# A change to a kernel

A Trainium2 kernel in Tile for eight cores. Each change is traced through the code before it is run; then its result is given, and at the end why.

## The inputs

From the reference program:

~~~python
D_MODEL = 1024
BATCH = 1
SEQ = 512
DEPTH = 2
CHUNK = 64
N_A_LAYERS = DEPTH // 2
N_B_LAYERS = DEPTH - N_A_LAYERS
MIX_WIDTH = D_MODEL
MEM_TOKENS = 256
MEM_HEADS = 4
MEM_WIDTH = D_MODEL // 4
MEM_HEAD_DIM = MEM_WIDTH // MEM_HEADS
A_WIDTH = MIX_WIDTH - MEM_WIDTH
A_HEADS = 4
A_HEAD_DIM = A_WIDTH // A_HEADS
A_CONV = 4
B_HEAD_DIM = 64
B_HEADS = A_WIDTH // B_HEAD_DIM
B_WIDTH = B_HEADS * B_HEAD_DIM
BAND_CHUNKS = 9
BAND = BAND_CHUNKS * CHUNK
KV_PAD = BAND - CHUNK
MAX_REL = 128
REL_SIZE = MAX_REL + CHUNK
D_FF = ((8 * D_MODEL // 3 + 127) // 128) * 128
FFN_CONV = 3
A_IN = 4 * A_WIDTH + 2 * A_HEADS + MEM_WIDTH
B_IN = B_WIDTH + MEM_WIDTH
EPS = 1e-6
kernel_name = "yoco_mlstm_chunkband_memxattn_convffn"
_drawn_inputs = setup_float32
def setup_float32(seed: int = 0) -> dict:
    key = jax.random.key(0)
    ks = jax.random.split(key, 24)
    f32 = jnp.float32
    def nrm(k, shape, scale):
        return jax.random.normal(k, shape, f32) * scale
    gate_b = jnp.concatenate([
        nrm(ks[5], (N_A_LAYERS, A_HEADS), 0.1),
        jnp.linspace(3.0, 6.0, A_HEADS, dtype=f32)[None, :] + nrm(ks[6], (N_A_LAYERS, A_HEADS), 0.1),
    ], axis=-1)
    return {
        "x": nrm(ks[0], (BATCH, SEQ, D_MODEL), 1.0),
        "mem": nrm(ks[1], (BATCH, MEM_TOKENS, D_MODEL), 1.0),
        "norm_mix_g": 1.0 + nrm(ks[2], (DEPTH, D_MODEL), 0.1),
        "norm_ffn_g": 1.0 + nrm(ks[3], (DEPTH, D_MODEL), 0.1),
        "a_w_in": nrm(ks[4], (N_A_LAYERS, D_MODEL, A_IN), D_MODEL ** -0.5),
        "a_gate_b": gate_b,
        "a_conv_w": nrm(ks[7], (N_A_LAYERS, A_CONV, 2 * A_WIDTH), A_CONV ** -0.5),
        "a_conv_b": nrm(ks[8], (N_A_LAYERS, 2 * A_WIDTH), 0.02),
        "a_head_g": 1.0 + nrm(ks[9], (N_A_LAYERS, A_WIDTH), 0.1),
        "a_w_out": nrm(ks[10], (N_A_LAYERS, MIX_WIDTH, D_MODEL), MIX_WIDTH ** -0.5),
        "kv_norm_g": 1.0 + nrm(ks[11], (D_MODEL,), 0.1),
        "w_kv": nrm(ks[12], (D_MODEL, 2 * B_WIDTH), D_MODEL ** -0.5),
        "b_w_in": nrm(ks[13], (N_B_LAYERS, D_MODEL, B_IN), D_MODEL ** -0.5),
        "b_rel_bias": nrm(ks[14], (N_B_LAYERS, B_HEADS, REL_SIZE), 0.5),
        "b_w_out": nrm(ks[15], (N_B_LAYERS, MIX_WIDTH, D_MODEL), MIX_WIDTH ** -0.5),
        "mem_w_kv": nrm(ks[16], (DEPTH, D_MODEL, 2 * MEM_WIDTH), D_MODEL ** -0.5),
        "ffn_w_up": nrm(ks[17], (DEPTH, D_MODEL, 2 * D_FF), D_MODEL ** -0.5),
        "ffn_conv_w": nrm(ks[18], (DEPTH, FFN_CONV, D_FF), FFN_CONV ** -0.5),
        "ffn_conv_b": nrm(ks[19], (DEPTH, D_FF), 0.02),
        "ffn_w_down": nrm(ks[20], (DEPTH, D_FF, D_MODEL), D_FF ** -0.5),
        "final_g": 1.0 + nrm(ks[21], (D_MODEL,), 0.1),
    }
def setup_float32(seed=0):
    import zlib
    import numpy as np
    out = dict(_drawn_inputs(seed))
    spreads = {}
    factors = {'a_conv_b': 7.497, 'kv_norm_g': 2.909, 'ffn_conv_b': 4.31}
    for name, (base, spread) in spreads.items():
        noise = np.random.default_rng([zlib.crc32(name.encode()), seed]).standard_normal(out[name].shape)
        drawn = base * np.exp(spread * noise) if base else spread * noise
        out[name] = __import__('jax').numpy.asarray(drawn.astype(out[name].dtype))
    for name, factor in factors.items():
        out[name] = (out[name] * factor).astype(out[name].dtype)
    return out
def setup_inputs():
    return {k: jnp.asarray(v).astype(jnp.bfloat16) for k, v in setup_float32(0).items()}
~~~

## The kernel

This version passes the check below. Parts that the changes do not touch are left out, as marked.

~~~python
import math
import ml_dtypes
import numpy as np
import concourse.bass as bass
from concourse import mybir
BF = mybir.dt.bfloat16
F32 = mybir.dt.float32
ACT = mybir.ActivationFunctionType
ALU = mybir.AluOpType
AX = mybir.AxisListType
GROUPS = [list(range(8))]
ALL = ("core_a", "core_b", "hbm")
EPS = 1e-6
NEG = -1e30
FT = (128, 128, 96)
FO = (0, 128, 256)
def input_shard_spec():
    return {
        "b_rel_bias": (None, ("core_a", "core_b"), None),
        "ffn_conv_w": (None, None, ALL),
        "ffn_conv_b": (None, ALL),
        "a_head_g": (None, ALL),
    }
# ... lines 24 to 41 left out
def kernel(tc, ins, outs):
# ... lines 43 to 48 left out
    edram = nc.dram_tensor("edram", [2, 640], BF)
    def after(a, b):
        tc.add_manual_dep(a.ins, b.ins.name,
                          mybir.DependencyInfo(mybir.DependencyClass.Sync, mybir.DependencyReason.DATA),
                          reason="load pacing")
    with tc.sbuf_pool(name="sb", bufs=1) as sb, tc.sbuf_pool(name="wk", bufs=2) as wk, \
# ... lines 55 to 59 left out
        def st(shape, dt, name, pool=None, **kw):
            return (pool or where[0]).tile(shape, dt, name=name, **kw)
        def bank(name, dt=F32):
            return psp.tile([128, 512 if dt == F32 else 1024], dt, name=name, tag="ps")
        def act(o, i, f, bias=0.0, scale=1.0, **kw):
            return nc.scalar.activation(o, i, f, bias=bias, scale=scale, **kw)
        def mm(o, l, r, start, stop):
            return nc.tensor.matmul(o, l, r, start=start, stop=stop, skip_group_check=True)
        pending = []
        def ld(o, i, gate=None, paced=False):
            d = nc.sync.dma_start(out=o, in_=i)
            if gate is not None:
                after(d, gate)
            if paced:
                if len(pending) >= 2:
                    after(d, pending[-2])
                pending.append(d)
            return d
        stt = nc.vector.scalar_tensor_tensor
        tt = nc.vector.tensor_tensor
# ... lines 80 to 82 left out
        ident, anti, ones, onesE, tri = (consts[:, i] for i in range(5))
# ... lines 84 to 91 left out
        cols = st([128, 5], F32, "cols", sb)
# ... lines 93 to 97 left out
        epsc = st([128, 1], F32, "epsc", sb)[:]
# ... lines 99 to 101 left out
        zr = st([128, 512], F32, "zr")
        nc.vector.memset(zr[:], 0.0)
        onesf = st([128, 128], F32, "onesf")
# ... lines 105 to 107 left out
        wps = pwp.tile([128, 512], F32, name="wps")
        def warm(n):
            for _ in range(n):
                mm(wps[:], zt[:, 0:128], zt[:], True, True)
        pid = nc.sync.partition_id()
        pr = pid // 2
        half = pid % 2
        aw = ins["a_w_in"][0].rearrange("(k p) n -> p k n", p=128)
        wm = st([128, 8, 64], BF, "wm")
        wgt = st([128, 8, 2], BF, "wgt")
        wq = st([128, 8, 256], BF, "wq")
# ... lines 119 to 121 left out
        crow = st([5, 2, 192], BF, "crow")
        brow = st([1, 2, 192], BF, "brow")
        gb = st([128, 2], BF, "gb")
        ld(wq[:], aw[:, :, bass.ds(pr * 192, 256)])
        for q in range(2):
            ld(crow[0:4, q], ins["a_conv_w"][0, :, bass.ds(q * 768 + pr * 192, 192)])
            ld(brow[:, q], ins["a_conv_b"][:, bass.ds(q * 768 + pr * 192, 192)])
        ld(wgt[:, :, 0:1], aw[:, :, bass.ds(3072 + pr, 1)])
        ld(wgt[:, :, 1:2], aw[:, :, bass.ds(3076 + pr, 1)])
        for q in range(2):
            ld(gb[:, q:q + 1], ins["a_gate_b"][0:1, bass.ds(q * 4 + pr, 1)].to_broadcast([128, 1]))
        ld(wk_[:], aw[:, :, bass.ds(768 + pr * 192, 256)])
        memt = st([128, 2, 1024], BF, "memt")
        ld(memt[:], ins["mem"][0].rearrange("(i p) n -> p i n", p=128))
        wmk = st([128, 8, 128], BF, "wmk")
        wmv = st([128, 8, 64], BF, "wmv")
        for l in range(2):
            mw = ins["mem_w_kv"][l].rearrange("(k p) n -> p k n", p=128)
            ld(wmk[:, :, l * 64:l * 64 + 64], mw[:, :, bass.ds(pr * 64, 64)])
            ld(wmv[:, :, l * 32:l * 32 + 32], mw[:, :, bass.ds(256 + pid * 32, 32)])
        ld(wm[:], aw[:, :, bass.ds(3080 + pr * 64, 64)])
        ld(wv[:], aw[:, :, bass.ds(1536 + pid * 96, 96)])
        ld(wo[:], aw[:, :, bass.ds(2304 + pid * 96, 96)])
        xo = st([64, 1024], BF, "xo")
        ld(xo[:], x_in[bass.ds(pid * 64, 64), :])
        hg = st([96, 1], BF, "hg")
        ld(hg[:], ins["a_head_g"][0].rearrange("(c o) -> c o", o=1))
        etab = st([1, 2, 192], BF, "etab")
        ext = st([1, 2, 640], BF, "ext", sb)
        etf = st([1, 2, 192], F32, "etf")
        ld(etab[:, 0], ins["b_rel_bias"][0, bass.ds(half, 1), :])
# ... lines 153 to 157 left out
        wdn = [None, None]
        def load_up(l, gate=None):
            wup[l] = st([128, 8, 704], BF, f"wup{l}", sb if l == 0 else None)
            uw = ins["ffn_w_up"][l].rearrange("(k p) n -> p k n", p=128)
            for a in range(2):
                ld(wup[l][:, a * 4:a * 4 + 4, 352:704], uw[:, a * 4:a * 4 + 4, bass.ds(2816 + pid * 352, 352)],
                   gate, True)
            for a in range(2):
                ld(wup[l][:, a * 4:a * 4 + 4, 0:352], uw[:, a * 4:a * 4 + 4, bass.ds(pid * 352, 352)], gate, True)
        def load_dn(l, j, gate=None):
            if j == 0:
                wdn[l] = [sb.tile([128, 8, 1024], BF, name=f"wdn{l}{q}", tag=f"wdn{q}") for q in range(3)]
            dw = ins["ffn_w_down"][l].rearrange("(r x) n -> x r n", x=352)
            for r0 in (0, 2, 4, 6):
                ld(wdn[l][j][:FT[j], r0:r0 + 2], dw[FO[j]:FO[j] + FT[j], r0:r0 + 2, :], gate, True)
        ts = nc.vector.tensor_scalar
        tset = st([128, 1], F32, "tset", sb)
# ... lines 175 to 180 left out
        def xsum(i):
            junk = wk.tile([128, 1024], BF, name="junk")
            if i != 1:
                act(junk[:], xt[i][:], ACT.Square, scale=1.0 / 32, accum_out=ssx[:, i:i + 1])
            else:
                stt(junk[:], xt[i][:], 1.0 / 1024, xt[i][:], ALU.mult, ALU.mult, accum_out=ssx[:, i:i + 1])
        def xroot(i):
            act(rx[:, i:i + 1], ssx[:, i:i + 1], ACT.Sqrt, bias=epsc)
        def xtr(i):
            nc.vector.reciprocal(rx[:, i:i + 1], rx[:, i:i + 1])
            xs = wk.tile([128, 1024], BF, name="xs")
            nc.vector.tensor_scalar_mul(xs[:], xt[i][:], rx[:, i:i + 1])
            for k in range(8):
                c = (k % 2) * 512 + i * 128
                nc.tensor.transpose(tp[k // 2][:, c:c + 128], xs[:, k * 128:(k + 1) * 128], ident)
        xsum(0)
        xsum(1)
        xroot(0)
        xsum(2)
        xroot(1)
        gallf = st([128, 8, 6], F32, "gallf", sb)
        ptg = bank("pt", BF)
        for k in range(8):
            nc.tensor.transpose(ptg[:, k * 6:k * 6 + 6], grow[:, k * 128:(k + 1) * 128], ident[0:6, 0:6])
        xtr(0)
        warm(2)
        xsum(3)
        xroot(2)
        xtr(1)
        warm(1)
        nc.vector.tensor_copy(gallf[:], ptg[:, 0:48].rearrange("p (k g) -> p k g", k=8))
        xtr(2)
        xroot(3)
        act(tset[:], epsc, ACT.Exp)
        warm(1)
        xtr(3)
        for k in range(8):
            src = tp[k // 2][:, (k % 2) * 512:(k % 2) * 512 + 512]
            if k in (1, 3, 5):
                act(hT[:, k], src, ACT.Identity, scale=gallf[:, k, 0:1])
            else:
                nc.vector.tensor_scalar_mul(hT[:, k], src, gallf[:, k, 0:1])
        def proj(w, c0, c1, name, src, ps=None, p0=0):
            n = c1 - c0
            ps = bank(name) if ps is None else ps
            for k in range(8):
                mm(ps[p0:p0 + n], w[:, k, c0:c1], src(k), k == 0, k == 7)
            return ps
        hsrc = lambda k: hT[:, k, :]
        qk = []
        xcs = []
        pqs = []
        wqk2 = st([128, 8, 128], BF, "wqk2")
# ... lines 234 to 236 left out
        nc.gpsimd.tensor_scalar_mul(hgh[:], hg[:], 0.5)
        def pq_block(b):
            ps = proj((wq, wk_, wqk2)[b], 0, 128, "pq", hsrc)
            pqs.append(ps)
            if b == 1:
                xcs.append(None)
                return
            xc = st([128, 512], BF, f"xc{b}")
            nc.scalar.copy(xc[:], ps[:])
            xcs.append(xc)
        def conv_dve(b):
            y = st([128, 512], F32, "yc")
            act(y[:], pqs[b][:], ACT.Identity, bias=cbf[:, b:b + 1], scale=cwf[:, b, 3:4])
            for s_ in (1, 2, 3):
                stt(y[:, s_:], pqs[b][:, 0:512 - s_], cwf[:, b, 3 - s_:4 - s_], y[:, s_:], ALU.mult, ALU.add)
            th = wk.tile([128, 512], BF, name="th")
            act(th[:], y[:], ACT.Tanh, scale=0.5)
            z = st([128, 512], BF, f"qk{b}")
            stt(z[:], th[:], 1.0, y[:], ALU.add, ALU.mult)
            qk.append(z)
        def conv_block(b):
            xc = xcs[b]
            py = bank("py")
            for j, s in enumerate((0, 1, 2, 3)):
                mm(py[:, s:], dgw[:, b, 3 - s], xc[:, 0:512 - s], j == 0, False)
            if b < 2:
                mm(py[:], brow[:, b, 0:128], onesr[:], False, True)
            else:
                mm(py[0:64], brow[:, 0, 128:192], onesr[:], False, True)
                mm(py[64:128], brow[:, 1, 128:192], onesr[:], False, True)
            th = wk.tile([128, 512], BF, name="th")
            act(th[:], py[:], ACT.Tanh, scale=0.5)
            if b < 2:
                z = st([128, 512], BF, f"qk{b}")
                stt(z[:], th[:], 1.0, py[:], ALU.add, ALU.mult)
                qk.append(z)
            else:
                for h in range(2):
                    z = st([64, 512], BF, f"qk{b + h}")
                    sl = slice(h * 64, h * 64 + 64)
                    stt(z[:], th[sl], 1.0, py[sl], ALU.add, ALU.mult)
                    qk.append(z)
# ... lines 279 to 289 left out
        act(e1, e1, ACT.Ln, bias=cols[:, 3:4])
        tt(gi, pgv[:, 0], gb[:, 0:1].to_broadcast([128, 4]), ALU.add)
        cwf = st([128, 3, 4], F32, "cwf")
        pt = bank("pt", BF)
        for b, (q, c0, n, p0) in enumerate(((0, 0, 128, 0), (1, 0, 128, 0), (0, 128, 64, 0), (1, 128, 64, 64))):
            bb = min(b, 2)
            nc.tensor.transpose(pt[p0:p0 + n, bb * 4:bb * 4 + 4], crow[0:4, q, c0:c0 + n], ident[0:4, 0:4])
        nc.vector.tensor_copy(cwf[:], pt[:, 0:12].rearrange("p (b t) -> p b t", b=3))
        cbf = st([128, 2], F32, "cbf")
        ptb = bank("ptb", BF)
        nc.tensor.transpose(ptb[:, 0:1], brow[0:1, 1, 0:128], ident[0:1, 0:1])
        nc.vector.tensor_copy(cbf[:, 1:2], ptb[:, 0:1])
        dgw = st([128, 3, 4, 128], BF, "dgw")
        def build_dg(b):
            for t_ in range(4):
                nc.vector.tensor_scalar_mul(dgw[:, b, t_], ident, cwf[:, b, t_:t_ + 1])
        build_dg(0)
        act(tset[:], epsc, ACT.Tanh)
        stt(lf, gf, 0.0, e1, ALU.min, ALU.subtract)
        nc.vector.memset(pl[:, 0:1], 0.0)
        for i in range(1, 4):
            tt(pl[:, i:i + 1], pl[:, i - 1:i], lf[:, i - 1:i], ALU.add)
        pq_block(1)
        conv_block(0)
        pF = bank("pF")
        nc.tensor.matmul(pF[:, 0:4], trif, lf, start=True, stop=False, skip_group_check=True)
        nc.tensor.matmul(pF[:, 0:4], onesf[:], pl, start=False, stop=True, skip_group_check=True)
        Fc = gt[:, 6]
        nc.vector.tensor_copy(Fc, pF[:, 0:4])
        tt(aa, gi, Fc, ALU.subtract)
        acol = gt[:, 7]
        nc.vector.tensor_scalar_add(acol, aa, math.log(0.25 / math.sqrt(192.0)))
        dga = st([128, 4, 128], F32, "dga")
        dgf = st([128, 4, 128], F32, "dgf")
        for dst, col in ((dga, aa), (dgf, Fc)):
            tt(dst[:], identf.unsqueeze(1).to_broadcast([128, 4, 128]), col.unsqueeze(2).to_broadcast([128, 4, 128]),
               ALU.mult)
        pq_block(2)
        qm0 = st([64, 512], BF, "qm0")
        pqm = proj(wm, 0, 64, "pqm", hsrc)
        nc.scalar.mul(qm0[:], pqm[0:64], 0.125)
        pa = bank("pa")
        pfb = bank("pfb")
        nc.tensor.matmul(pa[:], onesf[:], dga[:].rearrange("p i t -> p (i t)"), start=True, stop=True)
        build_dg(2)
        conv_dve(1)
        nc.tensor.matmul(pfb[:], onesf[:], dgf[:].rearrange("p i t -> p (i t)"), start=True, stop=True)
        Mb = st([128, 512], F32, "Mb")
        nc.vector.tensor_tensor_scan(Mb[:], pa[:], zr[:], 0.0, ALU.max, ALU.max)
        nmd = st([128, 4, 128], F32, "nmd")
        tt(nmd[:], tri.unsqueeze(1).to_broadcast([128, 4, 128]), Mb[:].rearrange("p (i t) -> p i t", i=4),
           ALU.subtract)
        em = st([128, 512], F32, "em")
        Dm = [st([128, 512 - 128 * i], BF, f"Dm{i}") for i in range(4)]
        mT = st([128, 8, 256], BF, "mT")
        for i in range(2):
            pt = bank("pt", BF)
            for k in range(8):
                nc.tensor.transpose(pt[:, k * 128:(k + 1) * 128], memt[:, i, k * 128:(k + 1) * 128], ident)
            (nc.vector.tensor_copy if i else nc.scalar.copy)(
                mT[:, :, i * 128:(i + 1) * 128], pt[:].rearrange("p (k t) -> p k t", k=8))
        conv_block(2)
        tt(em[:], pfb[:], Mb[:], ALU.add)
        def dmask(i):
            act(Dm[i][:, 0:128], nmd[:, i], ACT.Exp, bias=acol[:, i:i + 1])
            if i < 3:
                act(Dm[i][:, 128:], Mb[:, 128 * (i + 1):512], ACT.Exp, bias=acol[:, i:i + 1], scale=-1.0)
        dmask(0)
        vt = st([128, 4, 96], BF, "vt")
        og = st([96, 512], BF, "og")
        ogg = st([96, 512], BF, "ogg")
        def vproj():
            pvt = bank("pvt")
            for i in range(4):
                for k in range(8):
                    mm(pvt[:, i * 96:i * 96 + 96], hT[:, k, i * 128:(i + 1) * 128], wv[:, k], k == 0, k == 7)
            nc.scalar.copy(vt[:], pvt[:, 0:384].rearrange("p (i d) -> p i d", i=4))
        def oproj():
            po_ = proj(wo, 0, 96, "po", hsrc)
            act(og[:], po_[0:96], ACT.Tanh, scale=0.5)
            ts(ogg[:], og[:], 1.0, hgh[:], ALU.add, ALU.mult)
        vproj()
        pk = bank("pk")
        for k in range(8):
            mm(pk[:, 0:256], wmk[:, k], mT[:, k], k == 0, k == 7)
        kmT = st([128, 256], BF, "kmT", sb)
        nc.vector.tensor_copy(kmT[:], pk[:, 0:256])
        pv = bank("pv")
        for i in range(2):
            for k in range(8):
                mm(pv[:, i * 64:i * 64 + 64], mT[:, k, i * 128:(i + 1) * 128], wmv[:, k], k == 0, k == 7)
        vm = st([128, 2, 64], BF, "vm", sb)
        nc.vector.tensor_copy(vm[:], pv[:, 0:128].rearrange("p (i d) -> p i d", i=2))
        oproj()
        dmask(1)
        evac_turn = [0]
        class Unit:
            def __init__(self, i, nk, score, vsel, po, r0, r1):
                self.a = (i, nk, score, vsel, po, r0, r1)
            def front(self):
                i, nk, score, vsel, po, r0, r1 = self.a
                ps = bank("psc")
                score(ps)
                nmx = wk.tile([128, 1], F32, name="nmx", bufs=6)
                nc.vector.tensor_reduce(nmx[:], ps[:, 0:nk], op=ALU.max, axis=AX.X, negate=True)
                self.p = wk.tile([128, 512], BF, name="prob", bufs=5)
                sm = wk.tile([128, 1], F32, name="sm", bufs=6)
                act(self.p[:, 0:nk], ps[:, 0:nk], ACT.Exp, bias=nmx[:], accum_out=sm[:])
                rc = wk.tile([128, 1], F32, name="rc", bufs=6)
                nc.vector.reciprocal(rc[:], sm[:])
                self.dg = wk.tile([128, 128], BF, name="dg", bufs=5)
                nc.vector.tensor_scalar_mul(self.dg[:], ident, rc[:])
            def back(self):
                i, nk, score, vsel, po, r0, r1 = self.a
                pt = bank("ptp")
                for b in range(nk // 128):
                    mm(pt[:, b * 128:(b + 1) * 128], self.p[:, b * 128:(b + 1) * 128], self.dg[:], True, True)
                self.pT = wk.tile([128, 512], BF, name="pT", bufs=4)
                evac_turn[0] = (evac_turn[0] + 1) % 3
                (nc.scalar.copy if evac_turn[0] else nc.vector.tensor_copy)(self.pT[:, 0:nk], pt[:, 0:nk])
            def pv(self):
                i, nk, score, vsel, po, r0, r1 = self.a
                nb = nk // 128
                for b in range(nb):
                    mm(po[r0:r1, i * 128:(i + 1) * 128], vsel(b), self.pT[:, b * 128:(b + 1) * 128],
                       b == 0, b == nb - 1)
        def mem_units(q, kk, l, po):
            return [Unit(i, 256, (lambda ps, i=i: mm(ps[:, 0:256], q[:, i * 128:(i + 1) * 128], kk, True, True)),
                         (lambda b: vm[:, b, l * 32:l * 32 + 32]), po, 96, 128) for i in range(4)]
        mix = st([128, 2, 512], BF, "mix", sb)
        pmo = bank("pmo")
        mu = mem_units(qm0, kmT[0:64], 0, pmo)
        pnum = bank("pnum")
        pden = bank("pden")
        sds = []
        def s_block(i):
            n = 512 - 128 * i
            sl = slice(i * 128, (i + 1) * 128)
            ps = bank("pS")
            mm(ps[:, 0:n], qk[1][:, sl], qk[0][:, i * 128:], True, False)
            mm(ps[:, 0:n], qk[3][:, sl], qk[2][:, i * 128:], False, True)
            sd = wk.tile([128, 512], BF, name="sd", bufs=4)
            tt(sd[:, 0:n], ps[:, 0:n], Dm[i][:], ALU.mult)
            sds.append(sd)
        def n_block(i):
            n = 512 - 128 * i
            mm(pden[:, i * 128:], ones, sds[i][:, 0:n], i == 0, i == 3)
            mm(pnum[0:96, i * 128:], vt[:, i], sds[i][:, 0:n], i == 0, i == 3)
        dmx = st([128, 512], F32, "dmx")
        sqn = st([96, 512], BF, "sqn")
        def head_out(a):
            c = slice(a * 256, a * 256 + 256)
            act(sqn[:, c], pnum[0:96, c], ACT.Square)
            act(dmx[:, c], pden[:, c], ACT.Square, scale=math.sqrt(EPS / 2))
            stt(dmx[:, c], dmx[:, c], 1e-36, em[:, c], ALU.max, ALU.max)
            tt(mix[0:96, 0, c], pnum[0:96, c], ogg[:, c], ALU.mult)
        def head_v(a, pss):
            c = slice(a * 256, a * 256 + 256)
            mm(pss[:, c], onesE[0:96], sqn[:, c], True, True)
            stt(mix[:, 1, c], pss[:, c], 1.0 / 192, dmx[:, c], ALU.mult, ALU.add)
        mu[0].front()
        s_block(0)
        mu[1].front()
        dmask(2)
        dmask(3)
        act(em[:], em[:], ACT.Exp, bias=cols[:, 4:5], scale=-2.0)
        s_block(1)
        mu[0].back()
        mu[2].front()
        s_block(2)
        n_block(0)
        mu[1].back()
        mu[3].front()
        s_block(3)
        mu[0].pv()
        n_block(1)
        mu[2].back()
        mu[1].pv()
        n_block(2)
        n_block(3)
        mu[3].back()
        head_out(0)
        pss = bank("pss")
        mu[2].pv()
        head_v(0, pss)
        mu[3].pv()
        head_out(1)
        act(tset[:], epsc, ACT.Sqrt)
        head_v(1, pss)
        nc.scalar.copy(mix[96:128, 0], pmo[96:128])
        xT = st([128, 8, 64], F32, "xT", sb)
        pt = bank("pt", BF)
        for k in range(8):
            nc.tensor.transpose(pt[:, k * 64:(k + 1) * 64], xo[:, k * 128:(k + 1) * 128], ident[0:64, 0:64])
        fpar = st([128, 3, 8], F32, "fpar", sb)
        ptf = bank("ptf", BF)
        for j in range(3):
            nc.tensor.transpose(ptf[0:FT[j], j * 8:j * 8 + 8], frow[:, FO[j]:FO[j] + FT[j]], ident[0:8, 0:8])
        nc.vector.tensor_copy(xT[:], pt[:, 0:512].rearrange("p (k t) -> p k t", k=8))
        for j in range(3):
            nc.vector.tensor_copy(fpar[0:FT[j], j], ptf[0:FT[j], j * 8:j * 8 + 8])
        warm(10)
        nc.vector.memset(ext[:], 0.0)
        nc.vector.tensor_copy(etf[:], etab[:])
# ... lines 494 to 499 left out
        for r0 in (0, 4):
# ... lines 501 to 506 left out
        early_cm.__exit__(None, None, None)
        late_cm = tc.sbuf_pool(name="late", bufs=1, reuse_waits="tile")
        where[0] = late_cm.__enter__()
        mixr = st([128, 8, 2, 64], BF, "mixr", sb)
# ... lines 511 to 526 left out
        def norm(xin, gi_, name, wm_=8):
            ps = bank("pn")
            xg = []
            for a in range(2):
                sq = wk.tile([128, 4, 64], BF, name="sqx")
                act(sq[:], xin[a], ACT.Square, scale=1.0 / 32)
                for k in range(4):
                    mm(ps[:, 0:64], ones, sq[:, k], a == 0 and k == 0, a == 1 and k == 3)
                if gi_ is None:
                    xg.append(xin[a])
                else:
                    t = wk.tile([128, 4, 64], F32, name="xg")
                    tt(t[:], xin[a], gallf[:, a * 4:a * 4 + 4, gi_:gi_ + 1].to_broadcast([128, 4, 64]), ALU.mult)
                    xg.append(t[:])
            warm(wm_)
            r = wk.tile([128, 64], F32, name="rn")
            act(r[:], ps[:, 0:64], ACT.Sqrt, bias=epsc)
            act(tset[:], epsc, ACT.Tanh)
            nc.vector.reciprocal(r[:], r[:])
            res = []
            for a in range(2):
                h = st([128, 4, 64], BF, f"{name}{a}")
                tt(h[:], xg[a], r[:].unsqueeze(1).to_broadcast([128, 4, 64]), ALU.mult)
                res.append(h)
            return res
        def allgather(h, name):
            res = [st([128, 4, 512], BF, f"{name}{a}", tag=f"ag{a}", bufs=2) for a in range(2)]
            with tc.collective(replica_groups=GROUPS, shared_outs=[g[:] for g in res], sems=2) as cc:
                incs = [cc.remote_dma_broadcast_einops(res[a][:], h[a][:], remote_sem=cc.sems[a],
                                                       repeat="R p k t -> S p k (R t)") for a in range(2)]
                for a in range(2):
                    cc.wait_inc(cc.sems[a], incs[a], acquire=[res[a][:]])
            return lambda k: res[k // 4][:, k % 4, :]
        def addres(ps, xin, name):
            o = st([128, 4, 64], F32, name)
            tt(o[:], ps[:, 0:256].rearrange("p (k t) -> p k t", k=4), xin, ALU.add)
            return o[:]
        def outproj(w, m, xin, name):
            pd = [bank("pout") for _ in range(2)]
            for a, rs in ((0, range(4)), (1, range(4)), (0, range(4, 8)), (1, range(4, 8))):
                for r in rs:
                    for c in range(4):
                        mm(pd[a][:, c * 64:c * 64 + 64], w[:, r, (a * 4 + c) * 128:(a * 4 + c + 1) * 128], m(r),
                           r == 0 and c == 0, r == 7)
            return [addres(pd[a], xin[a], f"{name}{a}") for a in range(2)]
        def ffn(l, xin, gi_, name, in_window, after_send):
# ... lines 573 to 578 left out
            def up(dst, j, off, ks):
                if dst[j] is None:
                    dst[j] = bank("pup")
                for k in ks:
                    m_ = mm(dst[j][0:FT[j]], w[:, k, off + FO[j]:off + FO[j] + FT[j]], src(k), k == 0, k == 7)
                return m_
# ... lines 585 to 595 left out
            with tc.collective(replica_groups=GROUPS, shared_outs=[g[:] for g in ar_], sems=3) as cc:
                incs = []
                ys, zs = [], []
                def conv(j):
                    n = FT[j]
                    y = wk.tile([128, 512], F32, name="y")
                    act(y[:n], pgs[j][:n], ACT.Identity, bias=fpar[:n, j, 6 + l:7 + l],
                        scale=fpar[:n, j, l * 3 + 2:l * 3 + 3])
                    for s in (1, 2):
                        stt(y[:n, s:], pgs[j][:n, 0:512 - s], fpar[:n, j, l * 3 + 2 - s:l * 3 + 3 - s], y[:n, s:],
                            ALU.mult, ALU.add)
                    ys.append(y)
                def silu(j):
                    n = FT[j]
                    th = wk.tile([128, 512], BF, name="th")
                    act(th[:n], ys[j][:n], ACT.Tanh, scale=0.5)
                    z = wk.tile([128, 512], BF, name="z", bufs=3)
                    stt(z[:n], th[:n], 1.0, ys[j][:n], ALU.add, ALU.mult)
                    zs.append(z)
                def send(j):
                    n = FT[j]
                    a_ = st([n, 512], BF, f"a{name}{j}")
                    stt(a_[:], pus[j][:n], 0.5, zs[j][:n], ALU.mult, ALU.mult)
                    incs.append(cc.remote_dma_broadcast_einops(ar_[j][:], a_[:], remote_sem=cc.sems[j],
                                                               rearrange="R p (S t) -> S p R t"))
# ... lines 621 to 635 left out
            def down(a, j):
                for r in range(8):
                    for c in range(4):
                        mm(pd[a][:, c * 64:c * 64 + 64],
                           wdn[l][j][:FT[j], r, (a * 4 + c) * 128:(a * 4 + c + 1) * 128], ar_[j][:, r],
                           not seen[a], j == 2 and r == 7)
                        seen[a] = True
# ... lines 643 to 653 left out
        w1q = st([128, 8, 128], BF, "w1q")
        w1k = st([128, 8, 128], BF, "w1k")
        w1v = st([128, 8, 96], BF, "w1v")
        w1m = st([128, 8, 64], BF, "w1m")
        bias = [st([128, 512], BF, f"bias{h}") for h in range(2)]
        wout1_ = [None]
        def window0(gate):
# ... lines 661 to 668 left out
            ld(w1m[:], bw[:, :, bass.ds(768 + pr * 64, 64)], gate, True)
            ld(w1q[:, :, 0:64], bw[:, :, bass.ds(own, 64)], gate, True)
            ld(w1q[:, :, 64:128], bw[:, :, bass.ds(pr * 192 + 128, 64)], gate, True)
            ld(w1k[:, :, 0:64], kw[:, :, bass.ds(own, 64)], gate, True)
            ld(w1k[:, :, 64:128], kw[:, :, bass.ds(pr * 192 + 128, 64)], gate, True)
            ld(w1v[:, :, 0:64], kw[:, :, bass.ds(own + 768, 64)], gate, True)
            ld(w1v[:, :, 64:96], kw[:, :, bass.ds(pr * 192 + half * 32 + 896, 32)], gate, True)
            wout1 = wout1_[0] = st([128, 8, 1024], BF, "wout1", sb, tag="wout")
            ow = ins["b_w_out"][0]
            ov = ow[0:768, :].rearrange("(q x) n -> x q n", x=192)
            w1o = wout1[:].rearrange("p (q h) n -> p q h n", h=2)
            for h in range(2):
                ld(w1o[0:64, :, h], ov[h * 64:h * 64 + 64], gate, True)
                ld(w1o[64:96, :, h], ov[128 + h * 32:160 + h * 32], gate, True)
            ld(wout1[96:128], ow[768:1024, :].rearrange("(r p) n -> p r n", p=32), gate, True)
            load_up(1, gate)
        def fold1():
            for k in range(8):
                nc.vector.tensor_scalar_mul(w1m[:, k], w1m[:, k], gallf[:, k, 1:2])
                nc.vector.tensor_scalar_mul(w1q[:, k], w1q[:, k], gallf[:, k, 1:2])
            for k in range(8):
                nc.vector.tensor_scalar_mul(w1k[:, k], w1k[:, k], gallf[:, k, 4:5])
                nc.vector.tensor_scalar_mul(w1v[:, k], w1v[:, k], gallf[:, k, 4:5])
        x2 = ffn(0, x1, 2, "f0", window0, fold1)
        y1 = norm(x2, None, "y1")
        src = allgather(y1, "agy")
        pq = bank("pq1")
        pk = bank("pk1")
        pqm = bank("pqm")
        for ks in (range(4), range(4, 8)):
            for k in ks:
                mm(pqm[64:128], w1m[:, k], src(k), k == 0, k == 7)
            for k in ks:
                gate1 = mm(pq[:], w1q[:, k], src(k), k == 0, k == 7)
            for k in ks:
                mm(pk[:], w1k[:, k], src(k), k == 0, k == 7)
        qm1 = st([128, 512], BF, "qm1")
        nc.scalar.mul(qm1[64:128], pqm[64:128], 0.125)
        load_dn(1, 0, gate1)
        load_dn(1, 1, gate1)
        load_dn(1, 2, gate1)
        po1 = bank("po1")
        mu = mem_units(qm1[64:128], kmT[64:128], 1, po1)
        mu[0].front()
        mu[1].front()
        qT = [st([64, 512], BF, f"qT{h}") for h in range(2)]
        kT = [st([64, 512], BF, f"kT{h}") for h in range(2)]
        nc.scalar.mul(qT[0][:], pq[0:64], 0.125)
        nc.vector.tensor_scalar_mul(qT[1][:], pq[64:128], 0.125)
        nc.scalar.copy(kT[0][:], pk[0:64])
        nc.vector.tensor_copy(kT[1][:], pk[64:128])
        pvt = bank("pvt")
        for i in range(4):
            for k in range(8):
                mm(pvt[:, i * 96:i * 96 + 96], src(k)[:, i * 128:(i + 1) * 128], w1v[:, k], k == 0, k == 7)
        v1 = st([128, 4, 96], BF, "v1")
        nc.scalar.copy(v1[:], pvt[:, 0:384].rearrange("p (i d) -> p i d", i=4))
        def band(h, i):
            nk = 128 * (i + 1)
            def score(ps):
                mm(ps[:, 0:nk], qT[h][:, i * 128:(i + 1) * 128], kT[h][:, 0:nk], True, False)
                mm(ps[:, 0:nk], anti, bias[h][:, 512 - nk:512], False, True)
            c0, c1 = (0, 64) if h == 0 else (64, 96)
            return Unit(i, nk, score, (lambda b: v1[:, b, c0:c1]), po1, c0, c1)
        units = mu + [band(h, i) for i in (3, 2, 1, 0) for h in range(2)]
        nf, nb, npv = 2, 0, 0
        while npv < len(units):
            if nf < len(units):
                units[nf].front()
                nf += 1
            if nb < len(units) and nb < nf - 3 or nf == len(units) and nb < nf:
                units[nb].back()
                nb += 1
            if npv < nb - 1 or nb == len(units):
                units[npv].pv()
                npv += 1
        mix1 = st([128, 512], BF, "mix1")
        nc.vector.tensor_copy(mix1[:, 256:512], po1[:, 256:512])
        nc.scalar.copy(mix1[:, 0:256], po1[:, 0:256])
        act(tset[:], epsc, ACT.Sqrt)
        warm(8)
        mixr1 = st([128, 8, 64], BF, "mixr1")
        with tc.collective(replica_groups=GROUPS, shared_outs=[mixr1[:]], sems=1) as cc:
            (s,) = cc.sems
            n = cc.remote_dma_broadcast_einops(mixr1[:], mix1[:], remote_sem=s, rearrange="R p (S t) -> S p R t")
            cc.wait_inc(s, n, acquire=[mixr1[:]])
        x3 = outproj(wout1_[0], lambda r: mixr1[:, r], x2, "x3")
        def window1(gate):
            pass
        x4 = ffn(1, x3, 3, "f1", window1, lambda: None)
        hf = norm(x4, 5, "hf", 0)
        pt = bank("pt", BF)
# ... lines 761 to 772 left out
~~~

## The check

Each version is built for the chip and then run in the instruction-level simulator with its race detector on. The run must end, and the outputs must be finite and agree with the reference within bounds. A version can fail by a data race, a semaphore race, a deadlock, NaN or inf, wrong values, a read of memory that it has not written, or a refusal by the build. The simulator fills memory that was never written with NaN and refuses most reads of bytes that still belong to an earlier tile. Tile gives a tile its slot at its first write; tiles of one tag take their slots in the order in which the code first writes them, while other ready work may be reordered; a deadlock over slots is found when the kernel is built. The race detector takes semaphore waits and drains, with what follows from them, as order. Queue order serves between TensorE's matmuls and transposes, except in the row-tile case below; on another engine it does not order a compute instruction's write after an earlier compute instruction's read, whatever the distance. It also counts as data races, when nothing orders them, two engines on one PSUM bank and 32-partition quadrant, reads included; two matmuls from different row tiles of one tiling mode into one bank and quadrant; and two Pool instructions in which different Q7 cores both read or both write the same 16 partitions, the cores being counted from each operand's start partition. A wait on an engine's compute instruction covers its earlier compute instructions. Most reads of SBUF or PSUM bytes last written under another tensor's name are refused, padding included.

## Change 1, to the kernel above

~~~diff
--- before.py
+++ after.py
@@ -122,6 +122,8 @@
         crow = st([5, 2, 192], BF, "crow")
         brow = st([1, 2, 192], BF, "brow")
         gb = st([128, 2], BF, "gb")
+        memt = st([128, 2, 1024], BF, "memt")
+        ld(memt[:], ins["mem"][0].rearrange("(i p) n -> p i n", p=128))
         ld(wq[:], aw[:, :, bass.ds(pr * 192, 256)])
         for q in range(2):
             ld(crow[0:4, q], ins["a_conv_w"][0, :, bass.ds(q * 768 + pr * 192, 192)])
@@ -131,8 +133,6 @@
         for q in range(2):
             ld(gb[:, q:q + 1], ins["a_gate_b"][0:1, bass.ds(q * 4 + pr, 1)].to_broadcast([128, 1]))
         ld(wk_[:], aw[:, :, bass.ds(768 + pr * 192, 256)])
-        memt = st([128, 2, 1024], BF, "memt")
-        ld(memt[:], ins["mem"][0].rearrange("(i p) n -> p i n", p=128))
         wmk = st([128, 8, 128], BF, "wmk")
         wmv = st([128, 8, 64], BF, "wmv")
         for l in range(2):
@@ -193,6 +193,16 @@
             for k in range(8):
                 c = (k % 2) * 512 + i * 128
                 nc.tensor.transpose(tp[k // 2][:, c:c + 128], xs[:, k * 128:(k + 1) * 128], ident)
+        mT = st([128, 8, 256], BF, "mT")
+        mps = []
+        def mem_tr(i):
+            pt = bank("pt", BF)
+            for k in range(8):
+                nc.tensor.transpose(pt[:, k * 128:(k + 1) * 128], memt[:, i, k * 128:(k + 1) * 128], ident)
+            mps.append(pt)
+        def mem_evac(i):
+            (nc.vector.tensor_copy if i else nc.scalar.copy)(
+                mT[:, :, i * 128:(i + 1) * 128], mps[i][:].rearrange("p (k t) -> p k t", k=8))
         xsum(0)
         xsum(1)
         xroot(0)
@@ -207,13 +217,14 @@
         xsum(3)
         xroot(2)
         xtr(1)
-        warm(1)
+        mem_tr(0)
         nc.vector.tensor_copy(gallf[:], ptg[:, 0:48].rearrange("p (k g) -> p k g", k=8))
         xtr(2)
         xroot(3)
-        act(tset[:], epsc, ACT.Exp)
-        warm(1)
+        mem_evac(0)
+        mem_tr(1)
         xtr(3)
+        mem_evac(1)
         for k in range(8):
             src = tp[k // 2][:, (k % 2) * 512:(k % 2) * 512 + 512]
             if k in (1, 3, 5):
@@ -227,6 +238,42 @@
                 mm(ps[p0:p0 + n], w[:, k, c0:c1], src(k), k == 0, k == 7)
             return ps
         hsrc = lambda k: hT[:, k, :]
+        evac_turn = [0]
+        class Unit:
+            def __init__(self, i, nk, score, vsel, po, r0, r1):
+                self.a = (i, nk, score, vsel, po, r0, r1)
+            def front(self):
+                i, nk, score, vsel, po, r0, r1 = self.a
+                ps = bank("psc")
+                score(ps)
+                nmx = wk.tile([128, 1], F32, name="nmx", bufs=6)
+                nc.vector.tensor_reduce(nmx[:], ps[:, 0:nk], op=ALU.max, axis=AX.X, negate=True)
+                self.p = wk.tile([128, 512], BF, name="prob", bufs=5)
+                sm = wk.tile([128, 1], F32, name="sm", bufs=6)
+                act(self.p[:, 0:nk], ps[:, 0:nk], ACT.Exp, bias=nmx[:], accum_out=sm[:])
+                self.sm = sm
+            def norm(self):
+                rc = wk.tile([128, 1], F32, name="rc", bufs=6)
+                nc.vector.reciprocal(rc[:], self.sm[:])
+                self.dg = wk.tile([128, 128], BF, name="dg", bufs=5)
+                nc.vector.tensor_scalar_mul(self.dg[:], ident, rc[:])
+            def back(self):
+                i, nk, score, vsel, po, r0, r1 = self.a
+                pt = bank("ptp")
+                for b in range(nk // 128):
+                    mm(pt[:, b * 128:(b + 1) * 128], self.p[:, b * 128:(b + 1) * 128], self.dg[:], True, True)
+                self.pT = wk.tile([128, 512], BF, name="pT", bufs=4)
+                evac_turn[0] = (evac_turn[0] + 1) % 3
+                (nc.scalar.copy if evac_turn[0] else nc.vector.tensor_copy)(self.pT[:, 0:nk], pt[:, 0:nk])
+            def pv(self):
+                i, nk, score, vsel, po, r0, r1 = self.a
+                nb = nk // 128
+                for b in range(nb):
+                    mm(po[r0:r1, i * 128:(i + 1) * 128], vsel(b), self.pT[:, b * 128:(b + 1) * 128],
+                       b == 0, b == nb - 1)
+        def mem_units(q, kk, l, po):
+            return [Unit(i, 256, (lambda ps, i=i: mm(ps[:, 0:256], q[:, i * 128:(i + 1) * 128], kk, True, True)),
+                         (lambda b: vm[:, b, l * 32:l * 32 + 32]), po, 96, 128) for i in range(4)]
         qk = []
         xcs = []
         pqs = []
@@ -305,12 +352,26 @@
                 nc.vector.tensor_scalar_mul(dgw[:, b, t_], ident, cwf[:, b, t_:t_ + 1])
         build_dg(0)
         act(tset[:], epsc, ACT.Tanh)
+        pk = bank("pk")
+        for k in range(8):
+            mm(pk[:, 0:256], wmk[:, k], mT[:, k], k == 0, k == 7)
+        kmT = st([128, 256], BF, "kmT", sb)
+        nc.vector.tensor_copy(kmT[:], pk[:, 0:256])
+        pv = bank("pv")
+        for i in range(2):
+            for k in range(8):
+                mm(pv[:, i * 64:i * 64 + 64], mT[:, k, i * 128:(i + 1) * 128], wmv[:, k], k == 0, k == 7)
+        vm = st([128, 2, 64], BF, "vm", sb)
+        nc.vector.tensor_copy(vm[:], pv[:, 0:128].rearrange("p (i d) -> p i d", i=2))
+        pq_block(1)
         stt(lf, gf, 0.0, e1, ALU.min, ALU.subtract)
         nc.vector.memset(pl[:, 0:1], 0.0)
         for i in range(1, 4):
             tt(pl[:, i:i + 1], pl[:, i - 1:i], lf[:, i - 1:i], ALU.add)
-        pq_block(1)
+        qm0 = st([64, 512], BF, "qm0")
+        pqm = proj(wm, 0, 64, "pqm", hsrc)
         conv_block(0)
+        nc.scalar.mul(qm0[:], pqm[0:64], 0.125)
         pF = bank("pF")
         nc.tensor.matmul(pF[:, 0:4], trif, lf, start=True, stop=False, skip_group_check=True)
         nc.tensor.matmul(pF[:, 0:4], onesf[:], pl, start=False, stop=True, skip_group_check=True)
@@ -324,37 +385,6 @@
         for dst, col in ((dga, aa), (dgf, Fc)):
             tt(dst[:], identf.unsqueeze(1).to_broadcast([128, 4, 128]), col.unsqueeze(2).to_broadcast([128, 4, 128]),
                ALU.mult)
-        pq_block(2)
-        qm0 = st([64, 512], BF, "qm0")
-        pqm = proj(wm, 0, 64, "pqm", hsrc)
-        nc.scalar.mul(qm0[:], pqm[0:64], 0.125)
-        pa = bank("pa")
-        pfb = bank("pfb")
-        nc.tensor.matmul(pa[:], onesf[:], dga[:].rearrange("p i t -> p (i t)"), start=True, stop=True)
-        build_dg(2)
-        conv_dve(1)
-        nc.tensor.matmul(pfb[:], onesf[:], dgf[:].rearrange("p i t -> p (i t)"), start=True, stop=True)
-        Mb = st([128, 512], F32, "Mb")
-        nc.vector.tensor_tensor_scan(Mb[:], pa[:], zr[:], 0.0, ALU.max, ALU.max)
-        nmd = st([128, 4, 128], F32, "nmd")
-        tt(nmd[:], tri.unsqueeze(1).to_broadcast([128, 4, 128]), Mb[:].rearrange("p (i t) -> p i t", i=4),
-           ALU.subtract)
-        em = st([128, 512], F32, "em")
-        Dm = [st([128, 512 - 128 * i], BF, f"Dm{i}") for i in range(4)]
-        mT = st([128, 8, 256], BF, "mT")
-        for i in range(2):
-            pt = bank("pt", BF)
-            for k in range(8):
-                nc.tensor.transpose(pt[:, k * 128:(k + 1) * 128], memt[:, i, k * 128:(k + 1) * 128], ident)
-            (nc.vector.tensor_copy if i else nc.scalar.copy)(
-                mT[:, :, i * 128:(i + 1) * 128], pt[:].rearrange("p (k t) -> p k t", k=8))
-        conv_block(2)
-        tt(em[:], pfb[:], Mb[:], ALU.add)
-        def dmask(i):
-            act(Dm[i][:, 0:128], nmd[:, i], ACT.Exp, bias=acol[:, i:i + 1])
-            if i < 3:
-                act(Dm[i][:, 128:], Mb[:, 128 * (i + 1):512], ACT.Exp, bias=acol[:, i:i + 1], scale=-1.0)
-        dmask(0)
         vt = st([128, 4, 96], BF, "vt")
         og = st([96, 512], BF, "og")
         ogg = st([96, 512], BF, "ogg")
@@ -368,54 +398,6 @@
             po_ = proj(wo, 0, 96, "po", hsrc)
             act(og[:], po_[0:96], ACT.Tanh, scale=0.5)
             ts(ogg[:], og[:], 1.0, hgh[:], ALU.add, ALU.mult)
-        vproj()
-        pk = bank("pk")
-        for k in range(8):
-            mm(pk[:, 0:256], wmk[:, k], mT[:, k], k == 0, k == 7)
-        kmT = st([128, 256], BF, "kmT", sb)
-        nc.vector.tensor_copy(kmT[:], pk[:, 0:256])
-        pv = bank("pv")
-        for i in range(2):
-            for k in range(8):
-                mm(pv[:, i * 64:i * 64 + 64], mT[:, k, i * 128:(i + 1) * 128], wmv[:, k], k == 0, k == 7)
-        vm = st([128, 2, 64], BF, "vm", sb)
-        nc.vector.tensor_copy(vm[:], pv[:, 0:128].rearrange("p (i d) -> p i d", i=2))
-        oproj()
-        dmask(1)
-        evac_turn = [0]
-        class Unit:
-            def __init__(self, i, nk, score, vsel, po, r0, r1):
-                self.a = (i, nk, score, vsel, po, r0, r1)
-            def front(self):
-                i, nk, score, vsel, po, r0, r1 = self.a
-                ps = bank("psc")
-                score(ps)
-                nmx = wk.tile([128, 1], F32, name="nmx", bufs=6)
-                nc.vector.tensor_reduce(nmx[:], ps[:, 0:nk], op=ALU.max, axis=AX.X, negate=True)
-                self.p = wk.tile([128, 512], BF, name="prob", bufs=5)
-                sm = wk.tile([128, 1], F32, name="sm", bufs=6)
-                act(self.p[:, 0:nk], ps[:, 0:nk], ACT.Exp, bias=nmx[:], accum_out=sm[:])
-                rc = wk.tile([128, 1], F32, name="rc", bufs=6)
-                nc.vector.reciprocal(rc[:], sm[:])
-                self.dg = wk.tile([128, 128], BF, name="dg", bufs=5)
-                nc.vector.tensor_scalar_mul(self.dg[:], ident, rc[:])
-            def back(self):
-                i, nk, score, vsel, po, r0, r1 = self.a
-                pt = bank("ptp")
-                for b in range(nk // 128):
-                    mm(pt[:, b * 128:(b + 1) * 128], self.p[:, b * 128:(b + 1) * 128], self.dg[:], True, True)
-                self.pT = wk.tile([128, 512], BF, name="pT", bufs=4)
-                evac_turn[0] = (evac_turn[0] + 1) % 3
-                (nc.scalar.copy if evac_turn[0] else nc.vector.tensor_copy)(self.pT[:, 0:nk], pt[:, 0:nk])
-            def pv(self):
-                i, nk, score, vsel, po, r0, r1 = self.a
-                nb = nk // 128
-                for b in range(nb):
-                    mm(po[r0:r1, i * 128:(i + 1) * 128], vsel(b), self.pT[:, b * 128:(b + 1) * 128],
-                       b == 0, b == nb - 1)
-        def mem_units(q, kk, l, po):
-            return [Unit(i, 256, (lambda ps, i=i: mm(ps[:, 0:256], q[:, i * 128:(i + 1) * 128], kk, True, True)),
-                         (lambda b: vm[:, b, l * 32:l * 32 + 32]), po, 96, 128) for i in range(4)]
         mix = st([128, 2, 512], BF, "mix", sb)
         pmo = bank("pmo")
         mu = mem_units(qm0, kmT[0:64], 0, pmo)
@@ -435,48 +417,71 @@
             n = 512 - 128 * i
             mm(pden[:, i * 128:], ones, sds[i][:, 0:n], i == 0, i == 3)
             mm(pnum[0:96, i * 128:], vt[:, i], sds[i][:, 0:n], i == 0, i == 3)
+        conv_dve(1)
+        pq_block(2)
+        build_dg(2)
+        mu[0].front()
+        pa = bank("pa")
+        nc.tensor.matmul(pa[:], onesf[:], dga[:].rearrange("p i t -> p (i t)"), start=True, stop=True)
+        mu[1].front()
+        mu[0].norm()
+        conv_block(2)
+        Mb = st([128, 512], F32, "Mb")
+        nc.vector.tensor_tensor_scan(Mb[:], pa[:], zr[:], 0.0, ALU.max, ALU.max)
+        mu[2].front()
+        mu[1].norm()
+        pfb = bank("pfb")
+        nc.tensor.matmul(pfb[:], onesf[:], dgf[:].rearrange("p i t -> p (i t)"), start=True, stop=True)
+        nmd = st([128, 4, 128], F32, "nmd")
+        tt(nmd[:], tri.unsqueeze(1).to_broadcast([128, 4, 128]), Mb[:].rearrange("p (i t) -> p i t", i=4),
+           ALU.subtract)
+        em = st([128, 512], F32, "em")
+        Dm = [st([128, 512 - 128 * i], BF, f"Dm{i}") for i in range(4)]
+        def dmask(i):
+            act(Dm[i][:, 0:128], nmd[:, i], ACT.Exp, bias=acol[:, i:i + 1])
+            if i < 3:
+                act(Dm[i][:, 128:], Mb[:, 128 * (i + 1):512], ACT.Exp, bias=acol[:, i:i + 1], scale=-1.0)
+        mu[3].front()
+        mu[2].norm()
+        tt(em[:], pfb[:], Mb[:], ALU.add)
+        vproj()
+        dmask(0)
+        mu[0].back()
+        mu[3].norm()
+        mu[1].back()
+        s_block(0)
+        dmask(1)
+        s_block(1)
+        mu[2].back()
+        mu[0].pv()
+        mu[1].pv()
+        s_block(2)
+        dmask(2)
+        oproj()
+        dmask(3)
+        n_block(0)
+        s_block(3)
+        mu[3].back()
+        act(em[:], em[:], ACT.Exp, bias=cols[:, 4:5], scale=-2.0)
+        n_block(1)
+        mu[2].pv()
+        n_block(2)
+        n_block(3)
+        mu[3].pv()
         dmx = st([128, 512], F32, "dmx")
         sqn = st([96, 512], BF, "sqn")
-        def head_out(a):
-            c = slice(a * 256, a * 256 + 256)
+        pss = bank("pss")
+        hc = [slice(a * 256, a * 256 + 256) for a in range(2)]
+        for c in hc:
             act(sqn[:, c], pnum[0:96, c], ACT.Square)
             act(dmx[:, c], pden[:, c], ACT.Square, scale=math.sqrt(EPS / 2))
+        nc.scalar.copy(mix[96:128, 0], pmo[96:128])
+        act(tset[:], epsc, ACT.Sqrt)
+        for c in hc:
+            tt(mix[0:96, 0, c], pnum[0:96, c], ogg[:, c], ALU.mult)
             stt(dmx[:, c], dmx[:, c], 1e-36, em[:, c], ALU.max, ALU.max)
-            tt(mix[0:96, 0, c], pnum[0:96, c], ogg[:, c], ALU.mult)
-        def head_v(a, pss):
-            c = slice(a * 256, a * 256 + 256)
             mm(pss[:, c], onesE[0:96], sqn[:, c], True, True)
             stt(mix[:, 1, c], pss[:, c], 1.0 / 192, dmx[:, c], ALU.mult, ALU.add)
-        mu[0].front()
-        s_block(0)
-        mu[1].front()
-        dmask(2)
-        dmask(3)
-        act(em[:], em[:], ACT.Exp, bias=cols[:, 4:5], scale=-2.0)
-        s_block(1)
-        mu[0].back()
-        mu[2].front()
-        s_block(2)
-        n_block(0)
-        mu[1].back()
-        mu[3].front()
-        s_block(3)
-        mu[0].pv()
-        n_block(1)
-        mu[2].back()
-        mu[1].pv()
-        n_block(2)
-        n_block(3)
-        mu[3].back()
-        head_out(0)
-        pss = bank("pss")
-        mu[2].pv()
-        head_v(0, pss)
-        mu[3].pv()
-        head_out(1)
-        act(tset[:], epsc, ACT.Sqrt)
-        head_v(1, pss)
-        nc.scalar.copy(mix[96:128, 0], pmo[96:128])
         xT = st([128, 8, 64], F32, "xT", sb)
         pt = bank("pt", BF)
         for k in range(8):
@@ -681,20 +686,22 @@
                 ld(w1o[0:64, :, h], ov[h * 64:h * 64 + 64], gate, True)
                 ld(w1o[64:96, :, h], ov[128 + h * 32:160 + h * 32], gate, True)
             ld(wout1[96:128], ow[768:1024, :].rearrange("(r p) n -> p r n", p=32), gate, True)
-            load_up(1, gate)
         def fold1():
             for k in range(8):
-                nc.vector.tensor_scalar_mul(w1m[:, k], w1m[:, k], gallf[:, k, 1:2])
-                nc.vector.tensor_scalar_mul(w1q[:, k], w1q[:, k], gallf[:, k, 1:2])
+                act(w1k[:, k], w1k[:, k], ACT.Identity, scale=gallf[:, k, 4:5])
             for k in range(8):
-                nc.vector.tensor_scalar_mul(w1k[:, k], w1k[:, k], gallf[:, k, 4:5])
-                nc.vector.tensor_scalar_mul(w1v[:, k], w1v[:, k], gallf[:, k, 4:5])
+                act(w1m[:, k], w1m[:, k], ACT.Identity, scale=gallf[:, k, 1:2])
+            tt(w1q[:], w1q[:], gallf[:, :, 1:2].to_broadcast([128, 8, 128]), ALU.mult)
+            tt(w1v[:], w1v[:], gallf[:, :, 4:5].to_broadcast([128, 8, 96]), ALU.mult)
         x2 = ffn(0, x1, 2, "f0", window0, fold1)
         y1 = norm(x2, None, "y1")
         src = allgather(y1, "agy")
         pq = bank("pq1")
         pk = bank("pk1")
         pqm = bank("pqm")
+        qm1 = st([128, 512], BF, "qm1")
+        qT = st([128, 512], BF, "qT")
+        kT = st([128, 512], BF, "kT")
         for ks in (range(4), range(4, 8)):
             for k in ks:
                 mm(pqm[64:128], w1m[:, k], src(k), k == 0, k == 7)
@@ -702,8 +709,10 @@
                 gate1 = mm(pq[:], w1q[:, k], src(k), k == 0, k == 7)
             for k in ks:
                 mm(pk[:], w1k[:, k], src(k), k == 0, k == 7)
-        qm1 = st([128, 512], BF, "qm1")
         nc.scalar.mul(qm1[64:128], pqm[64:128], 0.125)
+        nc.scalar.mul(qT[:], pq[:], 0.125)
+        nc.vector.tensor_copy(kT[:], pk[:])
+        load_up(1, gate1)
         load_dn(1, 0, gate1)
         load_dn(1, 1, gate1)
         load_dn(1, 2, gate1)
@@ -711,12 +720,10 @@
         mu = mem_units(qm1[64:128], kmT[64:128], 1, po1)
         mu[0].front()
         mu[1].front()
-        qT = [st([64, 512], BF, f"qT{h}") for h in range(2)]
-        kT = [st([64, 512], BF, f"kT{h}") for h in range(2)]
-        nc.scalar.mul(qT[0][:], pq[0:64], 0.125)
-        nc.vector.tensor_scalar_mul(qT[1][:], pq[64:128], 0.125)
-        nc.scalar.copy(kT[0][:], pk[0:64])
-        nc.vector.tensor_copy(kT[1][:], pk[64:128])
+        mu[0].norm()
+        mu[2].front()
+        mu[1].norm()
+        mu[0].back()
         pvt = bank("pvt")
         for i in range(4):
             for k in range(8):
@@ -726,22 +733,21 @@
         def band(h, i):
             nk = 128 * (i + 1)
             def score(ps):
-                mm(ps[:, 0:nk], qT[h][:, i * 128:(i + 1) * 128], kT[h][:, 0:nk], True, False)
+                mm(ps[:, 0:nk], qT[h * 64:h * 64 + 64, i * 128:(i + 1) * 128], kT[h * 64:h * 64 + 64, 0:nk],
+                   True, False)
                 mm(ps[:, 0:nk], anti, bias[h][:, 512 - nk:512], False, True)
             c0, c1 = (0, 64) if h == 0 else (64, 96)
             return Unit(i, nk, score, (lambda b: v1[:, b, c0:c1]), po1, c0, c1)
         units = mu + [band(h, i) for i in (3, 2, 1, 0) for h in range(2)]
-        nf, nb, npv = 2, 0, 0
-        while npv < len(units):
-            if nf < len(units):
-                units[nf].front()
-                nf += 1
-            if nb < len(units) and nb < nf - 3 or nf == len(units) and nb < nf:
-                units[nb].back()
-                nb += 1
-            if npv < nb - 1 or nb == len(units):
-                units[npv].pv()
-                npv += 1
+        nu = len(units)
+        for u in range(3, nu + 3):
+            if u < nu:
+                units[u].front()
+            if u - 1 < nu:
+                units[u - 1].norm()
+            if u - 2 < nu:
+                units[u - 2].back()
+            units[u - 3].pv()
         mix1 = st([128, 512], BF, "mix1")
         nc.vector.tensor_copy(mix1[:, 256:512], po1[:, 256:512])
         nc.scalar.copy(mix1[:, 0:256], po1[:, 0:256])
~~~

### Trace

1. The diff, hunk by hunk.
- Loads: `memt` is loaded ahead of `wq`; the shape is unchanged.
- New `mT`, `mem_tr`, `mem_evac`: two BF banks of tag "ps", in place of two warms and a dummy `Exp` on `tset`.
- `Unit` moves up; `norm()` is split from `front()`, with `rc` and `dg` inside it.
- `pk`, `kmT`, `pv`, `vm`, `pq_block(1)`, `proj(wm, ...)` and `qm0` move earlier.
- The old `pq_block(2)` … `dmask(0)` block, `vproj()`, `oproj()` and `dmask(1)` are removed and re-placed in a new sequence with `conv_dve(1)`, `s_block`, `n_block`, `dmask`, `em`.
- `head_out` and `head_v` are inlined over `hc`.
- `load_up(1, ...)` moves from `window0` to after the layer 1 projections, gated by `gate1`.
- `fold1` uses ScalarE for `w1k`, `w1m` and one broadcast `tt` each for `w1q`, `w1v`.
- `qT` and `kT` become [128, 512] tiles; `band` slices them at `h * 64`; the unit loop is rewritten.

2. Transposes of `memt`. `ld(memt[:], ...)` precedes `mem_tr`, and `mT` halves 0:128 and 128:256 are both written before `pk` reads them. Bank demand: four `tp` tiles (their creation is left out), `ptg`, and two `pt` make at most seven; `ptg` is read by the `gallf` copy before `mem_tr(1)`, so its slot can come back. By data, no tile held there waits on a later one. The removed `act(tset[:], epsc, ACT.Exp)` wrote a scratch column that no printed line reads.

3. Index lists. `qk` is appended by `conv_block(0)`, then `conv_dve(1)`, then `conv_block(2)` (two entries), giving qk[0..3] as `s_block` expects. `xcs` receives block 0 (its call lies in left-out lines), None, block 2. `pqs[1]` is written by `pq_block(1)` before `conv_dve(1)`. `build_dg(2)` precedes `conv_block(2)`. The order is intact.

4. The layer 0 unit slots. `prob` and `dg` have 5 slots, `pT` 4, `nmx`, `sm` and `rc` 6; four units use at most 4 of each. Norms 0, 1, 2 precede `mu[0].back()`, and `mu[3].norm()` precedes `mu[3].back()`, so each `self.dg` exists. `vm` and `kmT` are written before `mem_units` is called.

5. Banks in the new sequence, by first write: `pq` 2, psc0, `pa`, psc1, `py`, psc2, `pfb`, psc3, `pvt`, ptp0, ptp1, pS0, pS1, ptp2, `pmo`, pS2, `po`, `pden`, `pnum`, pS3, ptp3. By data, those whose release needs a later tile are `pmo` (needs ptp3), `pden` and `pnum` (need pS3): three held at the worst point. The slot count of `psp` is in left-out lines, but nothing here adds a fourth. No cycle appears.

6. Masks against their readers. The reader is `tt(sd[:, 0:n], ps[:, 0:n], Dm[i][:], ALU.mult)` in `s_block(i)`; the only writers are the two `act` calls in `dmask(i)`. Trip 0: `dmask(0)` stands before `mu[0].back()`, then `s_block(0)`: written first. Trip 1: `dmask(1)` then `s_block(1)`: written first. Trip 2: the new text reads
`mu[1].pv()` / `s_block(2)` / `dmask(2)` / `oproj()`.
Trip 3: `dmask(3)` stands above `s_block(3)`.
So trip 2 is reversed. In the version before, `dmask(2)` and `dmask(3)` stood between `mu[1].front()` and `s_block(1)`.

7. Does anything else fill `Dm[2]`? It is `st([128, 512 - 128 * i], BF, f"Dm{i}")`, a [128, 256] tile with its own name and one buffer. No memset and no other store names it. Could reordering save it? Tile derives dependencies from the traced access order: the `tt` read comes first, so `dmask(2)` becomes a write after that read and is held behind it. There is no edge from the mask to the multiply. All 256 columns of `Dm[2]` are thus read with no store before them. This is fixed by the code order and holds on every schedule.

8. Consequence. The slot is given at the first write, and here a read is traced ahead of it. If an address is bound, those bytes either have never been written or last belonged to another tensor; both are refused as reads. If the fill value were let through, NaN would enter `sds[2]`, then `n_block(2)`, `pden` and `pnum`. How the builder treats a read with no earlier writer is not shown.

9. `em` order: `tt(em[:], pfb[:], Mb[:], ALU.add)`, then the in-place `Exp` after `dmask(3)`, then `stt(dmx...)`. This is sound. `acol`, `nmd` and `Mb` precede `dmask(0)`. `ogg` from `oproj()` precedes its `tt` into `mix`. In the `hc` loop the second matmul into `pss` follows the VectorE read of columns 0:256; this is the same tile and bank, which Tile serializes across engines.

10. Row tiles in `band`. For h = 1 the score matmul contracts over partitions 64:128, so its array rows are the upper half; the following `anti` matmul uses all 128 rows. The Trainium skill's PSUM page warns about different row tiles in one bank and quadrant. Here the two are a 64-row tile and a full-array tile, hence not two tiles of one mode. Heads 0 and 1 write separate `psc` tiles, and a reused slot waits for the `Exp` and `tensor_reduce` that read it. The operand start partitions match: `qT` and `kT` both at `h * 64`. Head contents are right too, since `w1q` and `w1k` columns 64:128 land on rows 64:128.

11. The layer 1 loop: nu = 12, u runs 3..14. At u = 3: front 3, norm 2, back 1, pv 0. At u = 8: front 8, norm 7, back 6, pv 5. At u = 12: norm 11, back 10, pv 9; at u = 14: pv 11 only. Units 0–2 have their fronts, norms 0–1 and back 0 before the loop. `prob` holds at most four and `pT` at most three. The loop closes.

12. `fold1` and loads. `gallf[:, k, 4:5]` is a [128, 1] fp32 scale, legal for ScalarE. `gallf[:, :, 1:2].to_broadcast([128, 8, 128])` matches `w1q`; both inputs start at partition 0. `load_up(1, gate1)` still precedes `load_dn` in the `pending` chain, and `gate1` is set by the matmul loop above. The body of `window0` is partly left out; the `wup` tile is simply created later.

13. Weighing. One fault stands: `s_block(2)` reads `Dm[2]` before `dmask(2)` writes it, certain on every schedule and met inside layer 0, before any output. The forecast is a read of unwritten or foreign bytes; a build refusal, or NaN if the read were let through, are the lesser possibilities.

Verdict before the run: it reads memory that it has not written, or goes out of bounds (chance of passing: 3 in 100).

### Result

The version read memory that it had not written, or went out of bounds.

~~~text
concourse.bass_interp.WorkerFailure: Worker process crashed during simulation: 1 (exit code 1), 2 (exit code 1), 3 (exit code 1), 4 (exit code 1), 5 (exit code 1), 6 (exit code 1), 7 (exit code 1), 8 (exit code 1)
Worker 1 raised RuntimeError: Attempt to read data for sbuf tensor Dm2_536 (id: 94) accessed memory that's uninitialized
(The other workers' errors are in this exception's `raised`, and on stderr.)
~~~

## Trying a fix

Steps 6 and 7 found this fault. The message's `Dm2_536` is the tile `Dm[2]`, which the multiply in `s_block(2)` reads before `dmask(2)` stores it; the uninitialized SBUF read follows on every worker. A repair has to put `dmask(2)` ahead of `s_block(2)`.

~~~diff
--- before.py
+++ after.py
@@ -456,6 +456,6 @@
         mu[0].pv()
         mu[1].pv()
+        dmask(2)
         s_block(2)
-        dmask(2)
         oproj()
         dmask(3)
~~~

Both stores of `dmask(2)` now precede the multiply, so all 256 columns of `Dm[2]` are written and the read waits for them. `nmd`, `Mb` and `acol` are ready by then, and no new tile or bank is asked for. The other masks already stand ahead of their readers. The risk is a second fault hidden so far, in the layer 1 score matmuls over 64 rows or the moved loads, since the run stopped inside layer 0. Chance of passing: 77 in 100.

The patched version passed the check.

The run confirms that the printed order was the fault and that the later risks named in the forecast do not fail the check; it was not run on a chip. The patch cures the fault and gives up no part of the change, only the place of `dmask(2)` behind `s_block(2)`. Directly below `dmask(1)` the code shows another place for it. The message prints only worker 1's error; "on every worker" rests on the shared code.

## Why change 1 failed

Unwritten memory may not be read: that rule comes from the check. Tile orders accesses to the same bytes as the code traces them, so a write traced after a read is held behind it and supplies nothing to it. In the first kernel `dmask(2)` and `dmask(3)` stood above `s_block(1)`, which protected these lines.

The result on a chip would be wrong too (not run): the scores would be multiplied by whatever SBUF held, and `sds[2]` feeds `pden` and `pnum`, columns 256:512.

The trace in hindsight. The forecast was right. Step 6 decided it, by setting each `dmask(i)` against its `s_block(i)`; step 7 closed the two escapes, another writer and reordering. Both hold.

The list in step 5 leaves out `pss`, which is first written after ptp3 and needs no later tile for its release. The bounds in step 11 are loose: by the code order the loop holds three `prob` and two `pT` tiles. Step 8 left open whether the builder would refuse or NaN would pass: the version was built, and the read was refused as uninitialized, not as another tile's bytes.

Step 2 (the `tp` tiles), step 3 (the call for block 0), step 5 (the slot count of `psp`) and step 12 (`window0`) rested partly on left-out lines. The trace named no second fault, and none showed: the patched version keeps everything else it examined and passed.

To carry over. When a change re-interleaves helpers that write and read per-index tiles, such as `dmask(i)` and `s_block(i)`, check for every index that the write is traced before the read. Tile keeps the traced order of a read and a write of the same bytes and does not turn a late write into a producer.
